# A change to a kernel

A Trainium2 kernel in raw Bass. Each change is traced through the code before it is run; then its result is given, and at the end why.

## The inputs

From the reference program:

~~~python
D_MODEL = 1024
BATCH = 1
SEQ = 256
DEPTH = 2
DN_HEADS = 8
DN_DK = 128
DN_DV = 128
DN_CONV = 4
DN_CHUNK = 64
SB_HEADS = 8
SB_DH = 64
SB_BLOCK = 128
D_FF = 3584
N_EXPERTS = 8
TOP_K = 2
MOE_BLOCK = 128
EPS = 1e-6
N_DENSE = (DEPTH + 1) // 2
N_MOE = DEPTH // 2
N_BRANCH = 2
DN_QK = DN_HEADS * DN_DK
DN_V = DN_HEADS * DN_DV
SB_W = SB_HEADS * SB_DH
_WIDTHS = (2 * DN_QK + DN_V, DN_V, DN_HEADS, DN_HEADS, SB_W, SB_W, SB_W, N_BRANCH * D_MODEL)
IN_COLS = sum(_WIDTHS)
SPLIT_AT = tuple(int(s) for s in np.cumsum(_WIDTHS)[:-1])
N_A_LAYERS = DEPTH // 2
N_B_LAYERS = DEPTH - N_A_LAYERS
D_FF_2 = 2816
RMS_EPS = 1e-6
S5_GROUP_CH = 16
S5_GROUPS = D_MODEL // S5_GROUP_CH
S5_STATE = 64
DT_MIN = 0.001
DT_MAX = 0.1
N_HEADS = 16
HEAD_DIM = D_MODEL // N_HEADS
N_KV_HEADS = 4
Q_PER_KV = N_HEADS // N_KV_HEADS
CMP_LEN = 32
CMP_STRIDE = 16
CMP_HIDDEN = 2 * HEAD_DIM
SEL_LEN = 64
SEL_TOPN = 8
WIN = 512
WIN_QB = 128
SEL_QB = 64
N_BRANCH_2 = 3
ATTN_SCALE = HEAD_DIM ** -0.5
def setup_inputs(seed=0):
    out = dict(first_inputs(seed))
    for name, value in second_inputs(seed + 1).items():
        if name != "x":
            out[name + "_2"] = value
    return out
def setup_inputs(seed=0):
    import zlib
    import numpy as np
    out = dict(_drawn_inputs(seed))
    spreads = {}
    factors = {'dn_out_norm': 4.417,
     'router_b': 4.964,
     'ffn1_norm_2': 4.886,
     'mix_norm_2': 6.028,
     'ffn2_norm_2': 5.365,
     's5_a_re_2': 64.0,
     's5_a_im_2': 2.705,
     's5_log_dt_2': 2.775,
     's5_b_re_2': 3.764,
     's5_b_im_2': 3.806,
     's5_c_re_2': 3.769,
     's5_c_im_2': 3.762,
     'kv_norm_2': 8.0,
     'k_norm_cmp_2': 36.566,
     'k_norm_slc_2': 8.0,
     'k_norm_win_2': 8.0,
     'cmp_pos_k_2': 8.0,
     'q_norm_2': 8.0,
     'cmp_pos_v_2': 8.0}
    for name, (base, spread) in spreads.items():
        noise = np.random.default_rng([zlib.crc32(name.encode()), seed]).standard_normal(out[name].shape)
        drawn = base * np.exp(spread * noise) if base else spread * noise
        out[name] = __import__('jax').numpy.asarray(drawn.astype(out[name].dtype))
    for name, factor in factors.items():
        out[name] = (out[name] * factor).astype(out[name].dtype)
    return out
~~~

## The kernel

This version passes the check below. Parts that the changes do not touch are left out, as marked.

~~~python
from contextlib import ExitStack
import concourse.bass as bass
from concourse import mybir
import numpy as np
F32 = mybir.dt.float32
U32 = mybir.dt.uint32
F32R = mybir.dt.float32r
ALU = mybir.AluOpType
ACT = mybir.ActivationFunctionType
AX = mybir.AxisListType.X
P = 128
TOK = 256
NT = TOK // P
D = 1024
KT = D // P
LAYERS = 2
HEADS = 8
FF1 = 3584
FF2 = 2816
EXPERTS = 8
BLK1 = FF1 // 256
BLK2 = FF2 // 256
STATES = 64
PAIRS = 32
QH = 16
NCMP = (TOK - 32) // 16 + 1
NEG = -1e30
EPS = 1e-6
RING = 6
UNIT = 2048
TWO_PI = 2 * np.pi
def columns(spec):
    at, out = 0, {}
    for name, width in spec:
        out[name] = at
        at += width
    out["width"] = at
    return out
CC = columns([("ident", 128), ("ones", 128), ("half_ones", 128), ("upper", 128), ("lower_strict", 128),
              ("key_after", 128), ("level0_lower", 128), ("level", 7 * 128), ("stick_mask", 384), ("iota", 8),
              ("cmp_add", NT * NCMP), ("cmp_mul", NT * NCMP), ("onehot", 511)])
PC = columns([("c", 8), ("ada_b", 96), ("norm_mix", 16), ("norm_ffn", 16), ("conv_w", 192), ("dn_out_norm", 2),
# ... lines 43 to 47 left out
UN = columns([("ada0", 24), ("ada1", 24), ("w_in0", 30), ("up0", 6), ("w_out0", 4), ("ffn", 3 * BLK1),
# ... lines 49 to 51 left out
NUNITS = UN["width"]
TOTAL = dict(
    norm_sq=1, norm_sum=1, norm_ln=1, norm_rs=1, norm_scaled=8, normed=8,
    ada_psum=4, ada_out=4,
    evac=30, conv_y=3, conv_out=3,
    ba=1,
    lvl_lt=6,
)
def program(nc, A):
    ctx = ExitStack()
    with ctx:
        def sb(name, cols, dt=F32):
            return ctx.enter_context(nc.sbuf_tensor(name, [P, cols], dt))
        sems = {}
        def sem(name):
            if name not in sems:
                sems[name] = ctx.enter_context(nc.semaphore(name))
            return sems[name]
        def at(name, count, stage=0, total=None):
            return sem(name), stage * (TOTAL[name] if total is None else total) + count
        with ExitStack() as plain:
            ring = [plain.enter_context(nc.sbuf_tensor(f"ring{r}", [P, UNIT], F32)) for r in range(RING)]
        ring_low = [sb(f"ring_low{r}", UNIT, F32R) for r in range(RING)]
        X = sb("x", KT * TOK)
        CON = sb("constants", CC["width"])
        PAR = sb("parameters", PC["width"])
        WORK = 28160
        HB, FSB, FGB = WORK, WORK + 2048, WORK + 3072
        with nc.sbuf_tensor("big", [P, WORK], F32) as BIG, nc.sbuf_tensor("tail", [P, 4096], F32) as TAIL:
            pass
        PARTS = sb("parts", WORK, F32R)
        TAIL_PARTS = sb("tail_parts", 4096, F32R)
        H = TAIL[:, 0:KT * TOK]
        FS = TAIL[:, 2048:3072]
        FG = TAIL[:, 3072:4096]
        RS = sb("inverse_rms", TOK)
        LNB = sb("log_mean_square", TOK)
        EPSB = sb("epsilon", 2)
        MOD = sb("modulation", 96)
        NSC = sb("norm_scale", 8)
        SM = sb("small", 1280)
        SMU = sb("small_idx", 32, U32)
        PS = ctx.enter_context(nc.psum_tensor("banks", [P, 8 * 512], F32))
        bank = [PS[:, b * 512:(b + 1) * 512] for b in range(8)]
        def view(t, off, dims, p0=0, pn=P):
            if t is BIG and off >= WORK:
                t, off = TAIL, off - WORK
            a = t if isinstance(t, bass.AP) else t[:, :]
            row = a.ap[0][0]
            return bass.AP(tensor=a.tensor, offset=a.offset + p0 * row + off, ap=[[row, pn]] + dims)
        def con(name, width=128, extra=0, p0=0, pn=P):
            return CON[p0:p0 + pn, CC[name] + extra:CC[name] + extra + width]
        def par(name, width, extra=0, p0=0, pn=P):
            return PAR[p0:p0 + pn, PC[name] + extra:PC[name] + extra + width]
        ident = con("ident")
# ... lines 107 to 109 left out
        PROJ, CONV, SC = 0, 15360, 21504
        Z_, SBQ, SBK, SBV, GATES = 24 * TOK, 32 * TOK, 36 * TOK, 40 * TOK, 44 * TOK
        SLOT = dict(A=0, B=2048, C=4096, D=SC, E=SC + 2048, F=SC + 4096)
        SQ0 = FSB
        EG, WT, ST = FSB, FGB, HB
        LTS, UBUF = (SLOT["A"], HB), SLOT["D"]
        OD, OSB = SLOT["E"], SLOT["F"]
        ZB, SP, VT = 0, 3072, SLOT["D"]
        GR, YE, YT, SELT, HG, YS = 0, 2048, 4096, 6144, 8192, 16384
        GD, HN, SEL, SELG, SLOTS = YE, YT, 24576, FSB, 26624
        ACC = 0
        GATE, MASK, PLACE, COUNT = 88, 104, 120, 136
        TC, TS, S5P, BBX, BBT, CX, PT1 = 0, 8192, 16384, 18432, 20480, 22528, 25600
        VR, VI, YR, YI, YB = 25600, 26624, BBX, BBX + 1024, S5P
        ROT = (VR, VI, FSB, FGB)
        KV, W1, SRC, KSQ, KRS, KT2 = 0, 3072, 11264, 13824, 14848, 15872
        KD, VN, BTAB, CB, BT, CP = 16896, 18944, 19968, 20352, 20832, 24928
        GT, KC, VC = 27700, 27800, 27864
        QB, OB, LG, PT, CPT = 0, 2048, 4096, 10240, HB
        def big(off, width, p0=0, pn=P):
            if off >= WORK:
                return TAIL[p0:p0 + pn, off - WORK:off - WORK + width]
            return BIG[p0:p0 + pn, off:off + width]
        def parts(off, width):
            if off >= WORK:
                return TAIL_PARTS[:, off - WORK:off - WORK + width]
            return PARTS[:, off:off + width]
        def w_high(room, n):
            return room[n % 2]
        def h_high(room):
            return room[2]
        ROOM = (18432, 20480, 22528)
        ROOM_S5 = (S5P, BBT, 26112)
        ROOM_KV = (3072, 5120, 7168)
        SPLITS, SPLIT_BLOCKS = {}, {}
# ... lines 145 to 149 left out
        INPUTS = {name: i for i, name in enumerate(SPLITS)}
        def unit_role(p):
            return (p % 2, p // 2) if p < 4 else (2, 0) if p == 4 else ((p - 5) % 3, 2 + (p - 5) // 3)
        def loop_rounds(blocks):
            return (blocks - 3) // 2
        tab_dram = A["tab"]
        HID = (6 * 512, 7 * 512 + 384)
        steps = {}
        def link(eng, name, ins):
            steps[name] = steps.get(name, 0) + 1
            ins.then_inc(sem(name), 1)
            eng.wait_ge(sem(name), steps[name])
        stage_no = {}
        def stage_end(eng, who):
            stage_no[who] = stage_no.get(who, 0) + 1
            eng.drain().then_inc(sem("stage_done"), 1)
            eng.wait_ge(sem("stage_done"), 4 * stage_no[who])
        stage = ctx.enter_context(nc.Block())
        @stage.sync
        def _(sp):
            sp.dma_start(PAR[:, :], A["par"]).then_inc(sem("inputs"), 16)
            for r in range(RING):
                sp.dma_start(ring[r][:, :], A["wall"][r]).then_inc(sem(f"loaded{r}"), 16)
            sp.dma_start(X[:, :], A["x"]).then_inc(sem("inputs"), 16)
            sp.dma_start(CON[:, :], A["con"]).then_inc(sem("inputs"), 16)
            whole = NUNITS // RING
            with sp.Fori(1, whole) as m:
                for r in range(RING):
                    sp.wait_ge(sem("unit_done"), m * RING + (r + 1 - RING))
                    sp.dma_start(ring[r][:, :], A["wall"][m * RING + r]).then_inc(sem(f"loaded{r}"), 16)
            for n in range(whole * RING, NUNITS):
                sp.wait_ge(sem("unit_done"), n - RING + 1)
                sp.dma_start(ring[n % RING][:, :], A["wall"][n]).then_inc(sem(f"loaded{n % RING}"), 16)
            sp.wait_ge(sem("result"), 1)
            sp.dma_start(A["out"], X[:, :]).then_inc(sem("stored"), 16)
            sp.wait_ge(sem("stored"), 16)
        @stage.tensor
        def _(pe):
            def arrived(n, more=0):
                pe.wait_ge(sem(f"loaded{n % RING}"), more * 16 + 16 * (n // RING + 1))
            def tile(n, k):
                return ring[n % RING][:, k * P:(k + 1) * P]
            def cols_unit(n, dst, kt=KT, tiles=2, src=H, rounds=0, width=TOK, src_off=0):
                arrived(n, rounds)
                for t in range(tiles):
                    for k in range(kt):
                        mm = pe.matmul(dst(t), tile(n, k * tiles + t),
                                       src[:, src_off + k * width:src_off + (k + 1) * width],
                                       start=(k == 0), stop=(k == kt - 1))
                mm.then_inc(sem("unit_done"), 1)
            def half(b, t):
                return bank[b][:, t * TOK:(t + 1) * TOK]
            def norm(i):
                pe.wait_ge(*at("norm_sq", 1, i))
                for t in range(KT):
                    mm = pe.matmul(half(7, 0), ones, big(SQ0 + t * TOK, TOK), start=(t == 0), stop=(t == KT - 1))
                mm.then_inc(sem("norm_sum"), 1)
                pe.wait_ge(*at("normed", 8, i))
            def ada(l):
                with pe.Fori(0, 4) as i:
                    for u in range(RING):
                        n = UN[f"ada{l}"] + u
                        pe.wait_ge(sem("weighted"), i * (RING * KT) + (n + 1) * KT)
                        for t in range(2):
                            for chain in range(2):
                                mm = pe.matmul(PS[:, bass.ds(i * 12 + (l * 48 + 2 * u + t), 1)],
                                               big(ACC + (2 * (u % 2) + chain) * TOK + t * P, P), ones[:, 0:1],
                                               start=(chain == 0), stop=(chain == 1))
                        mm.then_inc(sem("unit_done"), 1)
            def project(l):
                with pe.Fori(0, 5) as i:
                    for u in range(RING):
                        pe.wait_ge(sem("evac"), l * 30 + i * RING + u + 1)
                        cols_unit(UN[f"w_in{l}"] + u, lambda t: half(u, t), rounds=i)
                for n in range(NT):
                    for k in range(KT):
                        mm = pe.matmul(bank[6][:, n * 16:n * 16 + 16], H[:, k * TOK + n * P:k * TOK + (n + 1) * P],
                                       par("w_ba", 16, l * 128 + k * 16), start=(k == 0), stop=(k == KT - 1))
                mm.then_inc(sem("ba"), 1)
            def qkc(which, h, n):
                return big(CONV + (which * HEADS + h) * TOK + n * P, P)
            def delta(l):
# ... lines 232 to 244 left out
                for which in (1, 0):
                    for n in range(NT):
                        for h in range(HEADS):
                            b = 4 * (1 - which) + n * 2 + h // 4
                            mm = pe.matmul(bank[b][:, (h % 4) * P:(h % 4 + 1) * P], qkc(1, h, n), qkc(which, h, n),
                                           start=True, stop=True)
                    mm.then_inc(sem("kk"), 1)
                pe.wait_ge(*at("lmat", 1, l, 1))
                for c in range(16):
# ... lines 254 to 350 left out
            def combine(l):
                n = UN[f"up{l}"]
                for u in range(4):
                    cols_unit(n + u, lambda t: half(u, t), src=BIG, src_off=OD)
                for u in range(2):
                    cols_unit(n + 4 + u, lambda t: half(4 + 2 * u + t // 2, t % 2), kt=4, tiles=4, src=BIG, src_off=OSB)
                pe.wait_ge(*at("mixed", 1, l, 1))
                n = UN[f"w_out{l}"]
                for u in range(4):
                    cols_unit(n + u, lambda t: half(u, t), src=BIG, src_off=SLOT["D"])
                stage_end(pe, "pe")
            def up_all(n, par2, rounds=0):
                cols_unit(n, lambda t: half(2 * par2, t), rounds=rounds)
                cols_unit(n + 1, lambda t: half(2 * par2 + 1, t), rounds=rounds)
            def down_all(n, par2, first=False, rounds=0):
                arrived(n, rounds)
                for f in range(2):
                    for o in range(KT):
                        mm = pe.matmul(half(4 + o // 2, o % 2), ring[n % RING][:, (f * KT + o) * P:(f * KT + o + 1) * P],
                                       FG[:, par2 * 512 + f * TOK:par2 * 512 + (f + 1) * TOK],
                                       start=(first and f == 0 and o % 2 == 0), stop=True, skip_group_check=True)
                mm.then_inc(sem("unit_done"), 1)
            def up_slots(n, par2, rounds, e):
                for which in range(2):
                    arrived(n + which, rounds)
                    for t in range(2):
                        for k in range(KT):
                            mm = pe.matmul(bank[2 * par2 + which][:, t * P:(t + 1) * P], tile(n + which, k * 2 + t),
                                           BIG[:, bass.ds(e * 1024 + (HG + k * P), P)], start=(k == 0), stop=(k == KT - 1))
                    mm.then_inc(sem("unit_done"), 1)
            def down_slots(n, par2, first, rounds, e):
                arrived(n, rounds)
                for f in range(2):
                    for b in range(2):
                        mm = pe.matmul(bank[4 + b][:, :], FG[:, par2 * 512 + f * P:par2 * 512 + (f + 1) * P],
                                       ring[n % RING][:, f * 1024 + b * 512:f * 1024 + (b + 1) * 512],
                                       start=(first and f == 0), stop=True, skip_group_check=True)
                mm.then_inc(sem("unit_done"), 1)
            def product(o, high, low, in_high, in_low, start, stop, **kw):
                pe.matmul(o, high, in_high, start=start, stop=False, **kw)
                pe.matmul(o, high, in_low, start=False, stop=False, **kw)
                return pe.matmul(o, low, in_high, start=False, stop=stop, **kw)
# ... lines 393 to 435 left out
                def gated(count):
                    if isinstance(count, int) and count <= 0:
                        return
                    pe.wait_ge(sem("gated"), count)
# ... lines 440 to 541 left out
            def ffn2(name):
                nonlocal norms, done_blocks
                norm(norms)
                norms += 1
                ffn_split(name, BLK2, done_blocks, {"ffn1_0": ROOM_S5, "ffn1_1": ROOM_KV}.get(name, ROOM))
                done_blocks += BLK2
                if name != "ffn2_1":
                    stage_end(pe, "pe")
# ... lines 550 to 552 left out
            pe.wait_ge(sem("bb"), 1)
            for i in range(2):
                for k in range(KT):
                    mm = pe.transpose(bank[4 * i + k // 4][:, (k % 4) * P:(k % 4 + 1) * P], big(BBX + i * 1024 + k * P, P), ident)
            mm.then_inc(sem("bt_ps"), 1)
            pe.wait_ge(sem("bt"), 1)
            for k in range(KT + 1):
                if k < KT:
                    if k:
                        pe.wait_ge(sem("bu_read"), k)
                    for i in range(2):
                        for j in range(4):
                            mm = pe.matmul(half(j, i), BIG[32 * j:32 * j + 32, BBT + i * 1024 + k * P:BBT + i * 1024 + (k + 1) * P],
                                           H[32 * j:32 * j + 32, k * TOK:(k + 1) * TOK], start=True, stop=True)
                    mm.then_inc(sem("bu"), 1)
                if k:
                    kk = k - 1
                    pe.wait_ge(sem("rotated"), k)
                    if kk > 1:
                        pe.wait_ge(sem("y_out"), kk - 1)
                    for j in range(4):
                        pr = 4 * kk + j
                        for q, c in enumerate((0, 1, 2, 2)):
                            mm = pe.matmul(bank[4 + kk % 2][32 * j:32 * j + 32, 0:TOK], big(CX + c * 1024 + pr * 32, 32),
                                           big(ROT[q] + j * TOK, TOK), start=(q == 0), stop=(q == 3))
                    mm.then_inc(sem("y_ps"), 1)
            pe.wait_ge(sem("y_gelu"), 1)
            stage_end(pe, "pe")
            for u in range(4):
                cols_unit(UN["glu"] + u, lambda t: half(u, t), src=BIG, src_off=YB)
            stage_end(pe, "pe")
            ffn2("ffn2_0")
# ... lines 585 to 605 left out
            mm.then_inc(sem("bias_ps"), 1)
            pe.wait_ge(sem("w1_here"), 32)
            pe.wait_ge(sem("cmp_src"), 1)
            for i in range(2):
# ... lines 610 to 644 left out
            def qhead(h, n):
                p0 = 64 * (h % 2)
                return BIG[p0:p0 + 64, QB + (h // 2) * TOK + n * P:QB + (h // 2) * TOK + (n + 1) * P]
# ... lines 648 to 699 left out
        def _(ve):
            def lk(ins):
                link(ve, "vector_step", ins)
            def tt(out, a, b, op):
                return ve.tensor_tensor(out, a, b, op)
            def norm_v(i, scale_off, shift, dst=None, split=None, room=ROOM):
                dst = H if dst is None else dst
                tt(big(SQ0, 2048), X[:, :], X[:, :], ALU.mult).then_inc(sem("norm_sq"), 1)
                if split is not None:
                    w_low(UN[split], SPLITS[split] + 1, room)
                ve.wait_ge(*at("norm_rs", 1, i))
                for t in range(KT):
                    w = NSC[:, t:t + 1] if scale_off is None else par(scale_off[0], 1, scale_off[1] + t)
                    ve.scalar_tensor_tensor(dst[:, t * TOK:(t + 1) * TOK], X[:, t * TOK:(t + 1) * TOK], w, RS[:, :],
                                            ALU.mult, ALU.mult).then_inc(sem("norm_scaled" if shift else "normed"), 1)
            def w_low(n, count, room, i=0):
                ve.wait_ge(sem("w_high"), i * RING + count)
                r = n % RING
                tt(ring_low[r][:, :], ring[r][:, :], parts(w_high(room, n), UNIT).bitcast(F32), ALU.subtract)\
                    .then_inc(sem("w_low"), 1)
# ... lines 720 to 745 left out
            def ffn_loop(blocks, base, units0, expert=None, width=2 * TOK):
                b0 = base if expert is None else expert * blocks + base
                u0 = units0 if expert is None else expert * (3 * blocks) + units0
                def gate(par2, count, units):
                    ve.wait_ge(sem("silu"), count + 1)
                    ve.wait_ge(sem("unit_done"), units)
                    tt(FG[:, par2 * 512:par2 * 512 + width], FS[:, par2 * 512:par2 * 512 + width],
                       bank[2 * par2 + 1][:, 0:width], ALU.mult).then_inc(sem("gated"), 1)
# ... lines 754 to 764 left out
            def weigh(u, done, rounds):
                ve.wait_ge(sem(f"loaded{u}"), rounds * 16 + 16 * (done // RING + 1))
                if not (isinstance(rounds, int) and done < 2):
                    ve.wait_ge(sem("unit_done"), rounds * RING + (done - 1))
                for k in range(KT):
                    acc = big(ACC + (2 * (u % 2) + k % 2) * TOK, TOK)
                    w = ring[u][:, k * TOK:(k + 1) * TOK]
                    if k < 2:
                        ve.tensor_scalar(acc, w, SM[:, k:k + 1], None, ALU.mult).then_inc(sem("weighted"), 1)
                    else:
                        ve.wait_ge(sem("weighted"), rounds * (RING * KT) + (done * KT + k - 1))
                        ve.scalar_tensor_tensor(acc, w, SM[:, k:k + 1], acc, ALU.mult, ALU.add).then_inc(sem("weighted"), 1)
# ... lines 777 to 784 left out
            norms = 0
            def mod(l, part, t=0, w=8):
                return MOD[:, l * 48 + part * 8 + t:l * 48 + part * 8 + t + w]
            for l in range(LAYERS):
# ... lines 789 to 807 left out
                stage_end(ve, "ve")
                tt(big(SLOT["D"], 4096), big(CONV, 4096), big(CONV, 4096), ALU.mult).then_inc(sem("qk_sq"), 1)
                ve.wait_ge(*at("beta_exp", 1, l, 1))
                lk(ve.tensor_scalar(SM[:, 0:16], SM[:, 0:16], 1.0, None, ALU.add))
# ... lines 812 to 820 left out
                ve.wait_ge(*at("qk_rs", 1, l, 1))
                tt(big(CONV, 4096), big(CONV, 4096), big(SLOT["D"], 4096), ALU.mult).then_inc(sem("qk_normed"), 1)
                ve.wait_ge(*at("cum", 1, l, 1))
                lk(ve.tensor_copy(SM[:, 80:112], bank[4][:, 0:32]))
# ... lines 825 to 837 left out
                stage_end(ve, "ve")
                ve.wait_ge(*at("kk", 1, l, 2))
                for c in range(16):
                    ins = ve.scalar_tensor_tensor(big(SLOT["D"] + c * P, P), bank[c // 4][:, (c % 4) * P:(c % 4 + 1) * P],
                                                  SM[:, c:c + 1], big(SLOT["C"] + c * P, P), ALU.mult, ALU.mult)
                lk(ins)
                ve.nop().then_inc(sem("lmat"), 1)
                ve.wait_ge(*at("kk", 2, l, 2))
                for b in range(4):
                    tt(big(SLOT["B"] + b * 512, 512), bank[4 + b][:, :], big(SLOT["B"] + b * 512, 512), ALU.mult)
# ... lines 848 to 876 left out
                lk(ve.tensor_copy(big(SLOT["A"], 512), bank[0][:, :]))
                lk(ve.tensor_copy(big(SLOT["A"] + 512, 512), bank[1][:, :]))
# ... lines 879 to 884 left out
                lk(ve.tensor_copy(big(SLOT["A"] + 1024, 512), bank[6][:, :]))
                lk(ve.tensor_copy(big(SLOT["A"] + 1536, 512), bank[7][:, :]))
# ... lines 887 to 995 left out
                def dense_expert(e):
                    ffn_loop(BLK1, BLK1, UN["moe"], e)
                    ve.wait_ge(sem("unit_done"), e * (3 * BLK1) + (UN["moe"] + 3 * BLK1))
                    for b in range(4):
                        g = BIG[:, bass.ds(e * TOK + GR, TOK)]
                        for t in range(2):
                            ins = tt(big(YT + b * 512 + t * TOK, TOK), bank[4 + b][:, t * TOK:(t + 1) * TOK], g, ALU.mult)
                    ins.then_inc(sem("expert_out"), 1)
                    ve.wait_ge(sem("expert_out"), e + 2)
                    tt(big(YE, 2048), big(YE, 2048), big(YT, 2048), ALU.add).then_inc(sem("expert_sum"), 1)
# ... lines 1006 to 1048 left out
            PH, RN = 256, 512
# ... lines 1050 to 1060 left out
            PI = 3.1415925
# ... lines 1062 to 1087 left out
                def src(i):
                    return view(BIG, S5P + i * 512, [[16, 32], [1, 16]], p0, 64)
                def bc(off):
                    return view(SM, off, [[1, 32], [0, 16]], p0, 64)
                def dst(off):
                    return view(BIG, off + 16 * g, [[32, 32], [1, 16]], p0, 64)
# ... lines 1094 to 1108 left out
            ve.wait_ge(sem("bt_ps"), 1)
            for b in range(4):
                ins = ve.tensor_copy(big(BBT + b * 512, 512), bank[(0, 1, 4, 5)[b]][:, :])
            lk(ins)
            ve.nop().then_inc(sem("bt"), 1)
            ve.wait_ge(sem("tables"), 1)
            for k in range(KT):
                ve.wait_ge(sem("bu"), k + 1)
                vr, vi, t1, t2 = VR, VI, YR, YI
                if k:
                    ve.wait_ge(sem("rotated"), k)
                    ve.wait_ge(sem("y_ps"), k)
                pairs = [[TOK, 4], [1, TOK]]
                c, s = view(BIG, TC + k * 1024, pairs), view(BIG, TS + k * 1024, pairs)
                re, im = view(PS, 0, [[512, 4], [1, TOK]]), view(PS, TOK, [[512, 4], [1, TOK]])
                tt(view(BIG, vr, pairs), re, c, ALU.mult)
                tt(view(BIG, t1, pairs), im, s, ALU.mult)
                tt(view(BIG, vi, pairs), im, c, ALU.mult)
                tt(view(BIG, t2, pairs), re, s, ALU.mult).then_inc(sem("bu_read"), 1)
                ve.wait_ge(sem("bu_read"), k + 1)
                lk(tt(big(vr, 1024), big(vr, 1024), big(t1, 1024), ALU.add))
                lk(tt(big(vi, 1024), big(vi, 1024), big(t2, 1024), ALU.subtract))
                for j in range(4):
                    m = view(SM, 32 + 4 * k + j, [[0, TOK]])
                    ve.tensor_tensor_scan(big(YR + j * TOK, TOK), m, big(vr + j * TOK, TOK), 0.0, ALU.mult, ALU.add)
                    ins = ve.tensor_tensor_scan(big(YI + j * TOK, TOK), m, big(vi + j * TOK, TOK), 0.0, ALU.mult, ALU.add)
                ins.then_inc(sem("scanned"), 1)
                if k:
                    kk = k - 1
                    ve.wait_ge(sem("y_ps"), k)
                    ve.scalar_tensor_tensor(big(YB + kk * TOK, TOK), H[:, kk * TOK:(kk + 1) * TOK], par("s5_d", 1, kk),
                                            bank[4 + kk % 2][:, 0:TOK], ALU.mult, ALU.add).then_inc(sem("y_out"), 1)
            ve.wait_ge(sem("y_ps"), KT)
            kk = KT - 1
            ve.scalar_tensor_tensor(big(YB + kk * TOK, TOK), H[:, kk * TOK:(kk + 1) * TOK], par("s5_d", 1, kk),
                                    bank[4 + kk % 2][:, 0:TOK], ALU.mult, ALU.add).then_inc(sem("y_out"), 1)
            stage_end(ve, "ve")
            ve.wait_ge(sem("glu_sig"), 4)
            lk(tt(big(SLOT["D"], 2048), big(SLOT["D"], 2048), big(YB, 2048), ALU.mult))
            tt(X[:, :], X[:, :], big(SLOT["D"], 2048), ALU.add)
            stage_end(ve, "ve")
            ffn2("ffn2_0", 0)
            norm_v(norms, ("kv_norm", 0), False)
            norms += 1
            for u in range(6):
                ve.wait_ge(sem("unit_done"), UN["kv"] + u + 1)
                ve.tensor_copy(big(KV + u * 512, 512), bank[u][:, :])
            stage_end(ve, "ve")
# ... lines 1157 to 1167 left out
            def refine(y, m, t):
                lk(tt(t, y, y, ALU.mult))
                lk(tt(t, t, m, ALU.mult))
                lk(ve.tensor_scalar(t, t, -0.5, 1.5, ALU.mult, ALU.add))
                lk(tt(y, y, t, ALU.mult))
# ... lines 1173 to 1213 left out
            stage_end(ve, "ve")
            tt(big(PT, 2048), big(QB, 2048), big(QB, 2048), ALU.mult).then_inc(sem("q_sq"), 1)
            ve.wait_ge(sem("gate_exp"), 1)
            lk(ve.tensor_scalar(big(GT, 96), big(GT, 96), 1.0, None, ALU.add))
# ... lines 1218 to 1227 left out
            W_ = QH * NCMP
# ... lines 1229 to 1253 left out
            for br in range(2):
# ... lines 1255 to 1276 left out
                for h in range(QH):
                    ve.wait_ge(sem("pt_ps"), br * 16 + h + 1)
                    ve.tensor_copy(big(PT + h * 384, 384), bank[h % 8][:, 0:384]).then_inc(sem("pt_out"), 1)
                ve.wait_ge(sem("o_branch"), br + 1)
                for b in range(4):
# ... lines 1282 to 1292 left out
        def _(se):
            act = se.activation
            def lk(ins):
                link(se, "scalar_step", ins)
            def w_hi(n, room, i=0):
                se.wait_ge(sem(f"loaded{n % RING}"), i * 16 + 16 * (n // RING + 1))
                se.wait_ge(sem("unit_done"), i * RING + (n - 1))
                act(parts(w_high(room, n), UNIT), ring[n % RING][:, :], ACT.Copy).then_inc(sem("w_high"), 1)
            def ffn_split_s(name, blocks, base, room):
                n, b0 = UN[name], SPLIT_BLOCKS[name]
                def step(p, i=0):
# ... lines 1304 to 1312 left out
                    if which == 1:
                        se.wait_ge(sem("gated"), i * 2 + (base + b + 1))
                        act(parts(FSB + g, 512), FG[:, g:g + 512], ACT.Copy).then_inc(sem("g_high"), 1)
                act(parts(h_high(room), 2048), H, ACT.Copy).then_inc(sem("h_high"), 1)
                for p in range(5):
# ... lines 1318 to 1323 left out
            def norm_s(i, shift=None, split=None, room=ROOM):
# ... lines 1325 to 1332 left out
                if shift is not None:
                    l, part = shift
                    for t in range(KT):
                        se.wait_ge(sem("norm_scaled"), counts["scaled"] + t + 1)
                        act(H[:, t * TOK:(t + 1) * TOK], H[:, t * TOK:(t + 1) * TOK], ACT.Identity,
                            bias=MOD[:, l * 48 + part * 8 + t:l * 48 + part * 8 + t + 1]).then_inc(sem("normed"), 1)
                    counts["scaled"] += KT
            counts = {"scaled": 0}
# ... lines 1341 to 1343 left out
                def silu(par2, count, units):
                    se.wait_ge(sem("unit_done"), units)
                    c = count - 1
                    if not (isinstance(c, int) and c <= 0):
                        se.wait_ge(sem("gated"), c)
                    act(FS[:, par2 * 512:par2 * 512 + width], bank[2 * par2][:, 0:width], ACT.Silu).then_inc(sem("silu"), 1)
# ... lines 1350 to 1359 left out
            se.wait_ge(sem("inputs"), 48)
            act(SM[:, 0:8], par("c", 8), ACT.Silu).then_inc(sem("c_act"), 1)
            se.nop().then_inc(sem("evac"), 6)
            stage_end(se, "se")
            norms = 0
            for l in range(LAYERS):
                norm_s(norms, (l, 0))
                norms += 1
                with se.Fori(0, 2) as i:
                    for u in range(RING):
                        se.wait_ge(sem("unit_done"), i * RING + (UN[f"w_in{l}"] + u + 1))
                        act(BIG[:, bass.ds(i * 3072 + (PROJ + u * 512), 512)], bank[u][:, :], ACT.Copy).then_inc(sem("evac"), 1)
                with se.Fori(0, 3) as i:
                    for u in range(RING):
                        se.wait_ge(sem("unit_done"), i * RING + (UN[f"w_in{l}"] + 12 + u + 1))
                        act(BIG[:, bass.ds(i * 3072 + (PROJ + 6144 + u * 512), 512)], bank[u][:, :], ACT.Copy).then_inc(sem("evac"), 1)
                    se.wait_ge(sem("conv_tap"), i * 4 + (l * 12 + 4))
                    c = BIG[:, bass.ds(i * 2048 + CONV, 2048)]
# ... lines 1378 to 1475 left out
            def ffn2(name):
                nonlocal norms, done_blocks
                room = {"ffn1_0": ROOM_S5, "ffn1_1": ROOM_KV}.get(name, ROOM)
                norm_s(norms, split=name, room=room)
                se.wait_ge(*at("normed", 8, norms))
                norms += 1
                ffn_split_s(name, BLK2, done_blocks, room)
                done_blocks += BLK2
                if name != "ffn2_1":
                    stage_end(se, "se")
            act(SM[:, 0:32], par("log_dt", 32), ACT.Exp).then_inc(sem("s5_dt"), 1)
            se.wait_ge(sem("s5_mag_arg"), 1)
            lk(act(SM[:, 32:64], SM[:, 32:64], ACT.Exp))
# ... lines 1489 to 1493 left out
            norms += 1
            se.wait_ge(sem("y_out"), KT)
            act(big(YB, 2048), big(YB, 2048), ACT.Gelu_apprx_tanh).then_inc(sem("y_gelu"), 1)
            stage_end(se, "se")
            for u in range(4):
# ... lines 1499 to 1509 left out
            for br, t0 in enumerate((4, 8)):
                for g in range(4):
                    s0 = 64 * (g % 2)
                    for d0 in (0, 64):
                        se.dma_start(BIG[d0:d0 + 64, KD + br * 1024 + g * TOK:KD + br * 1024 + (g + 1) * TOK],
                                     BIG[s0:s0 + 64, KV + (t0 + g // 2) * TOK:KV + (t0 + g // 2 + 1) * TOK]).then_inc(sem("k_dup"), 16)
            se.wait_ge(sem("bias_tab"), 1)
            se.dma_start(tab_dram, BIG[0:QH, BTAB:BTAB + 384]).then_inc(sem("tab_out"), 16)
# ... lines 1518 to 1540 left out
            lk(act(big(PT + 2048, 2048), big(PT, 2048), ACT.Ln))
            act(big(PT + 2048, 2048), big(PT + 2048, 2048), ACT.Exp, scale=-0.5).then_inc(sem("q_rs"), 1)
            stage_end(se, "se")
            se.wait_ge(sem("cmp_arg"), 1)
            act(big(CP, 2 * QH * NCMP), big(CP, 2 * QH * NCMP), ACT.Exp).then_inc(sem("cmp_exp"), 1)
            stage_end(se, "se")
            stage_end(se, "se")
# ... lines 1548 to 1557 left out
            stage_end(se, "se")
            ffn2("ffn2_1")
        @stage.gpsimd
        def _(po):
            def lk(ins):
                link(po, "pool_step", ins)
            po.memset(EPSB[:, 0:1], EPS)
            po.memset(EPSB[:, 1:2], float(-0.5 * np.log(P))).then_inc(sem("eps_set"), 1)
            po.wait_ge(sem("inputs"), 48)
            stage_end(po, "po")
            for l in range(LAYERS):
                stage_end(po, "po")
                stage_end(po, "po")
                stage_end(po, "po")
                for s in range(6):
                    if s >= 2:
                        po.wait_ge(*at("level_u", 4 * (s - 1), l, 24))
                    for q in range(4):
                        po.tensor_tensor(view(BIG, LTS[s % 2] + q * 512, [[P, 4], [1, P]]), view(BIG, SLOT["C"] + q * 512, [[P, 4], [1, P]]),
                                         view(CON, CC["level"] + (s + 1) * P, [[0, 4], [1, P]]), ALU.mult).then_inc(sem("level_mask"), 1)
                stage_end(po, "po")
                stage_end(po, "po")
                stage_end(po, "po")
                stage_end(po, "po")
                stage_end(po, "po")
                if l == 0:
                    stage_end(po, "po")
            stage_end(po, "po")
            for e in range(EXPERTS):
                po.memset(big(YS + e * 1024, 1024), 0.0)
            stage_end(po, "po")
            stage_end(po, "po")
            stage_end(po, "po")
            stage_end(po, "po")
            for i, name in enumerate(("b_re", "b_im", "c_re", "c_im")):
                po.dma_start(big(S5P + i * 512, 512), A[name]).then_inc(sem("s5_here"), 16)
            for q in range(4):
                po.memset(view(BIG, TC + q * 2048, [[TOK, 8], [1, 1]]), 1.0)
                ins = po.memset(view(BIG, TS + q * 2048, [[TOK, 8], [1, 1]]), 0.0)
            lk(ins)
            po.wait_ge(sem("s5_trig"), 1)
            for q in range(4):
                c0, s0 = TC + q * 2048, TS + q * 2048
                for k in range(8):
                    n = 2 ** k
                    for p0 in range(0, n, 64):
                        w = min(n, 64)
                        def old(b):
                            return view(BIG, b + p0, [[TOK, 8], [1, w]])
                        def new(b):
                            return view(BIG, b + n + p0, [[TOK, 8], [1, w]])
# ... lines 1609 to 1612 left out
                        po.tensor_tensor(new(s0), old(s0), cw, ALU.mult)
                        lk(po.tensor_tensor(t1, old(s0), sw, ALU.mult))
                        lk(po.tensor_tensor(new(c0), new(c0), t1, ALU.subtract))
                        lk(po.tensor_tensor(t1, old(c0), sw, ALU.mult))
                        lk(po.tensor_tensor(new(s0), new(s0), t1, ALU.add))
            po.nop().then_inc(sem("tables"), 1)
            stage_end(po, "po")
            for k in range(KT):
                po.wait_ge(sem("scanned"), k + 1)
                c, s = big(TC + k * 1024, 1024), big(TS + k * 1024, 1024)
                po.tensor_tensor(big(ROT[0], 1024), c, big(YR, 1024), ALU.mult)
                po.tensor_tensor(big(ROT[1], 1024), s, big(YI, 1024), ALU.mult)
                po.tensor_tensor(big(ROT[2], 1024), s, big(YR, 1024), ALU.mult)
                lk(po.tensor_tensor(big(ROT[3], 1024), c, big(YI, 1024), ALU.mult))
                po.nop().then_inc(sem("rotated"), 1)
            stage_end(po, "po")
            stage_end(po, "po")
            stage_end(po, "po")
            for i, name in enumerate(("w1_k", "w1_v")):
                po.dma_start(big(W1 + i * 4096, 4096), A[name]).then_inc(sem("w1_here"), 16)
            stage_end(po, "po")
            stage_end(po, "po")
            stage_end(po, "po")
            stage_end(po, "po")
            stage_end(po, "po")
            stage_end(po, "po")
            stage_end(po, "po")
            stage_end(po, "po")
            stage_end(po, "po")
            stage_end(po, "po")
def laid_out(inputs):
    a = {k: np.asarray(v) for k, v in inputs.items()}
    def cols(w, kt=KT, tiles=2):
        k, n = w.shape
        return w.reshape(kt, P, n // (tiles * P), tiles * P).transpose(2, 1, 0, 3).reshape(-1, P, UNIT)
    def rows(w):
        return w.reshape(w.shape[0] // 256, 2, P, D).transpose(0, 2, 1, 3).reshape(-1, P, UNIT)
    def swiglu(w1, w3, w2):
        u1, u3, u2 = cols(w1), cols(w3), rows(w2)
        n = len(u1)
        out = [u1[0], u3[0]]
        for b in range(1, n):
            out += [u1[b], u3[b], u2[b - 1]]
        return out + [u2[n - 1]]
    wall = np.empty((NUNITS, P, UNIT), np.float32)
    at = 0
    def put(units):
        nonlocal at
        for u in units:
            wall[at] = u
            at += 1
# ... lines 1664 to 1677 left out
    def ffn2(i, l):
        w = a[f"ffn{i}_w_in_2"][l]
        put(swiglu(w[:, :FF2], w[:, FF2:], a[f"ffn{i}_w_out_2"][l]))
# ... lines 1681 to 1689 left out
    def chan(v):
        return v.reshape(-1, P).T
    def narrow(w):
        return w.reshape(KT, P, -1).transpose(1, 0, 2).reshape(P, -1)
    def spread(v):
        return np.broadcast_to(v, (P, v.size))
    def twice(v):
        return np.concatenate([v, v], 0)
    def by_state(v):
        return v.reshape(PAIRS, P).T
    def by_state3(v):
        return np.ascontiguousarray(v.reshape(PAIRS, P, 16).transpose(1, 0, 2).reshape(P, 512))
    par = np.zeros((P, PC["width"]), np.float32)
    def small(name, v):
        par[:v.shape[0], PC[name]:PC[name] + v.shape[1]] = v
# ... lines 1705 to 1730 left out
    small("rel_bias", a["rel_bias_2"])
    def first(w):
        return np.ascontiguousarray(twice(w.transpose(1, 0, 2).reshape(64, -1)))
    return {
# ... lines 1735 to 1743 left out
    def put(name, v, extra=0):
        con[:v.shape[0], CC[name] + extra:CC[name] + extra + v.shape[1]] = v
# ... lines 1746 to 1762 left out
    dist = np.arange(TOK)
    far = np.log(np.maximum(dist, 1).astype(np.float32) / np.float32(16)) / np.float32(np.log(128 / 16))
    bucket = np.where(dist < 16, dist, np.minimum(16 + (far * 16).astype(np.int32), 31))
    onehot = (np.arange(32)[:, None] == bucket[None, :]).astype(np.float32)
    put("onehot", onehot, 255)
    return con
def build(nc):
    A = {}
    for name, shape in (("wall", (NUNITS, P, UNIT)), ("par", (P, PC["width"])), ("con", (P, CC["width"])), ("x", (P, 2048)),
                        ("b_re", (P, 512)), ("b_im", (P, 512)), ("c_re", (P, 512)), ("c_im", (P, 512)),
                        ("w1_k", (P, 4096)), ("w1_v", (P, 4096))):
        A[name] = nc.dram_tensor(f"in_{name}", shape, F32, kind="ExternalInput").ap()
    A["tab"] = nc.dram_tensor("bias_table", (QH, 384), F32, kind="Internal").ap()
    A["out"] = nc.dram_tensor("out", (P, 2048), F32, kind="ExternalOutput").ap()
    program(nc, A)
def kernel(**inputs):
    import concourse.bacc as _bacc
    from concourse.bass_utils import run_bass_kernel_spmd as _run
    nc = _bacc.Bacc("TRN2", target_bir_lowering=False, num_devices=1)
    arrays = {f"in_{k}": v for k, v in laid_out(inputs).items()}
    build(nc)
    r = _run(nc, [arrays], core_ids=[0])
    got = np.asarray(r.results[0]["out"])
    return np.ascontiguousarray(got.reshape(P, KT, TOK).transpose(2, 1, 0).reshape(1, TOK, D))
~~~

## The check

Each version is built for the chip and then run in the instruction-level simulator with its race detector on. The run must end, and the outputs must be finite and agree with the reference within bounds. A version can fail by a data race, a semaphore race, a deadlock, NaN or inf, wrong values, a read of memory that it has not written, or a refusal by the build. The simulator fills memory that was never written with NaN and refuses most reads of bytes that still belong to an earlier tile. The race detector takes semaphore waits and drains, with what follows from them, as order. Queue order serves between TensorE's matmuls and transposes, except in the row-tile case below; on another engine it does not order a compute instruction's write after an earlier compute instruction's read, whatever the distance. It also counts as data races, when nothing orders them, two engines on one PSUM bank and 32-partition quadrant, reads included; two matmuls from different row tiles of one tiling mode into one bank and quadrant; and two Pool instructions in which different Q7 cores both read or both write the same 16 partitions, the cores being counted from each operand's start partition. A wait on an engine's compute instruction covers its earlier compute instructions. Most reads of SBUF or PSUM bytes last written under another tensor's name are refused, padding included.

## Change 1, to the kernel above

~~~diff
--- before.py
+++ after.py
@@ -57,7 +57,7 @@
     ba=1,
     lvl_lt=6,
 )
-def program(nc, A):
+def program(nc, A, DEBUG=None):
     ctx = ExitStack()
     with ctx:
         def sb(name, cols, dt=F32):
@@ -121,7 +121,8 @@
         GATE, MASK, PLACE, COUNT = 88, 104, 120, 136
         TC, TS, S5P, BBX, BBT, CX, PT1 = 0, 8192, 16384, 18432, 20480, 22528, 25600
         VR, VI, YR, YI, YB = 25600, 26624, BBX, BBX + 1024, S5P
-        ROT = (VR, VI, FSB, FGB)
+        def rot(k):
+            return (TC + (k - 1) * 1024, TS + (k - 1) * 1024, FSB, FGB) if k else (YB, YB + 1024, FSB, FGB)
         KV, W1, SRC, KSQ, KRS, KT2 = 0, 3072, 11264, 13824, 14848, 15872
         KD, VN, BTAB, CB, BT, CP = 16896, 18944, 19968, 20352, 20832, 24928
         GT, KC, VC = 27700, 27800, 27864
@@ -556,7 +557,7 @@
                     mm = pe.transpose(bank[4 * i + k // 4][:, (k % 4) * P:(k % 4 + 1) * P], big(BBX + i * 1024 + k * P, P), ident)
             mm.then_inc(sem("bt_ps"), 1)
             pe.wait_ge(sem("bt"), 1)
-            for k in range(KT + 1):
+            for k in range(KT + 2):
                 if k < KT:
                     if k:
                         pe.wait_ge(sem("bu_read"), k)
@@ -565,16 +566,16 @@
                             mm = pe.matmul(half(j, i), BIG[32 * j:32 * j + 32, BBT + i * 1024 + k * P:BBT + i * 1024 + (k + 1) * P],
                                            H[32 * j:32 * j + 32, k * TOK:(k + 1) * TOK], start=True, stop=True)
                     mm.then_inc(sem("bu"), 1)
-                if k:
-                    kk = k - 1
-                    pe.wait_ge(sem("rotated"), k)
+                if k > 1:
+                    kk = k - 2
+                    pe.wait_ge(sem("rotated"), kk + 1)
                     if kk > 1:
                         pe.wait_ge(sem("y_out"), kk - 1)
                     for j in range(4):
                         pr = 4 * kk + j
                         for q, c in enumerate((0, 1, 2, 2)):
                             mm = pe.matmul(bank[4 + kk % 2][32 * j:32 * j + 32, 0:TOK], big(CX + c * 1024 + pr * 32, 32),
-                                           big(ROT[q] + j * TOK, TOK), start=(q == 0), stop=(q == 3))
+                                           big(rot(kk)[q] + j * TOK, TOK), start=(q == 0), stop=(q == 3))
                     mm.then_inc(sem("y_ps"), 1)
             pe.wait_ge(sem("y_gelu"), 1)
             stage_end(pe, "pe")
@@ -1112,12 +1113,19 @@
             lk(ins)
             ve.nop().then_inc(sem("bt"), 1)
             ve.wait_ge(sem("tables"), 1)
+            def s5_out(k):
+                ve.wait_ge(sem("y_ps"), k + 1)
+                ve.scalar_tensor_tensor(big(YB + k * TOK, TOK), H[:, k * TOK:(k + 1) * TOK], par("s5_d", 1, k),
+                                        bank[4 + k % 2][:, 0:TOK], ALU.mult, ALU.add).then_inc(sem("y_out"), 1)
             for k in range(KT):
                 ve.wait_ge(sem("bu"), k + 1)
-                vr, vi, t1, t2 = VR, VI, YR, YI
-                if k:
+                vr, vi = VR, VI
+                t1, t2 = (YR, YI) if k < 3 else rot(k - 2)[:2]
+                if 0 < k < 3:
                     ve.wait_ge(sem("rotated"), k)
-                    ve.wait_ge(sem("y_ps"), k)
+                if k >= 3:
+                    ve.wait_ge(sem("y_ps"), k - 1)
+                    ve.wait_ge(sem("scanned"), k)
                 pairs = [[TOK, 4], [1, TOK]]
                 c, s = view(BIG, TC + k * 1024, pairs), view(BIG, TS + k * 1024, pairs)
                 re, im = view(PS, 0, [[512, 4], [1, TOK]]), view(PS, TOK, [[512, 4], [1, TOK]])
@@ -1128,20 +1136,17 @@
                 ve.wait_ge(sem("bu_read"), k + 1)
                 lk(tt(big(vr, 1024), big(vr, 1024), big(t1, 1024), ALU.add))
                 lk(tt(big(vi, 1024), big(vi, 1024), big(t2, 1024), ALU.subtract))
+                if k > 1:
+                    s5_out(k - 2)
+                if k >= 3:
+                    ve.wait_ge(sem("rotated"), k)
                 for j in range(4):
                     m = view(SM, 32 + 4 * k + j, [[0, TOK]])
                     ve.tensor_tensor_scan(big(YR + j * TOK, TOK), m, big(vr + j * TOK, TOK), 0.0, ALU.mult, ALU.add)
                     ins = ve.tensor_tensor_scan(big(YI + j * TOK, TOK), m, big(vi + j * TOK, TOK), 0.0, ALU.mult, ALU.add)
                 ins.then_inc(sem("scanned"), 1)
-                if k:
-                    kk = k - 1
-                    ve.wait_ge(sem("y_ps"), k)
-                    ve.scalar_tensor_tensor(big(YB + kk * TOK, TOK), H[:, kk * TOK:(kk + 1) * TOK], par("s5_d", 1, kk),
-                                            bank[4 + kk % 2][:, 0:TOK], ALU.mult, ALU.add).then_inc(sem("y_out"), 1)
-            ve.wait_ge(sem("y_ps"), KT)
-            kk = KT - 1
-            ve.scalar_tensor_tensor(big(YB + kk * TOK, TOK), H[:, kk * TOK:(kk + 1) * TOK], par("s5_d", 1, kk),
-                                    bank[4 + kk % 2][:, 0:TOK], ALU.mult, ALU.add).then_inc(sem("y_out"), 1)
+            s5_out(KT - 2)
+            s5_out(KT - 1)
             stage_end(ve, "ve")
             ve.wait_ge(sem("glu_sig"), 4)
             lk(tt(big(SLOT["D"], 2048), big(SLOT["D"], 2048), big(YB, 2048), ALU.mult))
@@ -1561,12 +1566,22 @@
         def _(po):
             def lk(ins):
                 link(po, "pool_step", ins)
+            def dump(name, ap):
+                if DEBUG is not None:
+                    n = DEBUG["n"] = DEBUG.get("n", 0) + 1
+                    d = nc.dram_tensor("dbg_" + name, list(ap.shape), F32, kind="ExternalOutput").ap()
+                    po.dma_start(d, ap).then_inc(sem("dbg"), 16)
+                    po.wait_ge(sem("dbg"), 16 * n)
             po.memset(EPSB[:, 0:1], EPS)
             po.memset(EPSB[:, 1:2], float(-0.5 * np.log(P))).then_inc(sem("eps_set"), 1)
             po.wait_ge(sem("inputs"), 48)
             stage_end(po, "po")
+            dump("mod", MOD[:, :])
             for l in range(LAYERS):
                 stage_end(po, "po")
+                dump(f"h{l}", H[:, :])
+                dump(f"proj{l}", big(PROJ, 15360))
+                dump(f"conv{l}", big(CONV, 6144))
                 stage_end(po, "po")
                 stage_end(po, "po")
                 for s in range(6):
@@ -1576,19 +1591,27 @@
                         po.tensor_tensor(view(BIG, LTS[s % 2] + q * 512, [[P, 4], [1, P]]), view(BIG, SLOT["C"] + q * 512, [[P, 4], [1, P]]),
                                          view(CON, CC["level"] + (s + 1) * P, [[0, 4], [1, P]]), ALU.mult).then_inc(sem("level_mask"), 1)
                 stage_end(po, "po")
+                dump(f"tt{l}", big(SLOT["F"], 2048))
                 stage_end(po, "po")
                 stage_end(po, "po")
+                dump(f"od{l}", big(OD, 2048))
                 stage_end(po, "po")
+                dump(f"osb{l}", big(OSB, 1024))
                 stage_end(po, "po")
+                dump(f"xmix{l}", X[:, :])
                 if l == 0:
                     stage_end(po, "po")
-            stage_end(po, "po")
+                    dump("xffn0", X[:, :])
+            stage_end(po, "po")
+            dump("gate", big(GR, 2048))
             for e in range(EXPERTS):
                 po.memset(big(YS + e * 1024, 1024), 0.0)
             stage_end(po, "po")
             stage_end(po, "po")
             stage_end(po, "po")
-            stage_end(po, "po")
+            dump("xffn1", X[:, :])
+            stage_end(po, "po")
+            dump("first", X[:, :])
             for i, name in enumerate(("b_re", "b_im", "c_re", "c_im")):
                 po.dma_start(big(S5P + i * 512, 512), A[name]).then_inc(sem("s5_here"), 16)
             for q in range(4):
@@ -1617,29 +1640,48 @@
                         lk(po.tensor_tensor(new(s0), new(s0), t1, ALU.add))
             po.nop().then_inc(sem("tables"), 1)
             stage_end(po, "po")
+            dump("s_ffn1_0", X[:, :])
             for k in range(KT):
                 po.wait_ge(sem("scanned"), k + 1)
                 c, s = big(TC + k * 1024, 1024), big(TS + k * 1024, 1024)
-                po.tensor_tensor(big(ROT[0], 1024), c, big(YR, 1024), ALU.mult)
-                po.tensor_tensor(big(ROT[1], 1024), s, big(YI, 1024), ALU.mult)
-                po.tensor_tensor(big(ROT[2], 1024), s, big(YR, 1024), ALU.mult)
-                lk(po.tensor_tensor(big(ROT[3], 1024), c, big(YI, 1024), ALU.mult))
+                to = rot(k)
+                po.tensor_tensor(big(to[0], 1024), c, big(YR, 1024), ALU.mult)
+                po.tensor_tensor(big(to[1], 1024), s, big(YI, 1024), ALU.mult)
+                if k:
+                    po.wait_ge(sem("y_ps"), k)
+                po.tensor_tensor(big(to[2], 1024), s, big(YR, 1024), ALU.mult)
+                lk(po.tensor_tensor(big(to[3], 1024), c, big(YI, 1024), ALU.mult))
                 po.nop().then_inc(sem("rotated"), 1)
             stage_end(po, "po")
-            stage_end(po, "po")
-            stage_end(po, "po")
+            dump("s5y", big(YB, 2048))
+            stage_end(po, "po")
+            dump("s_mix0", X[:, :])
+            stage_end(po, "po")
+            dump("s_ffn2_0", X[:, :])
             for i, name in enumerate(("w1_k", "w1_v")):
                 po.dma_start(big(W1 + i * 4096, 4096), A[name]).then_inc(sem("w1_here"), 16)
             stage_end(po, "po")
-            stage_end(po, "po")
-            stage_end(po, "po")
-            stage_end(po, "po")
-            stage_end(po, "po")
-            stage_end(po, "po")
-            stage_end(po, "po")
-            stage_end(po, "po")
-            stage_end(po, "po")
-            stage_end(po, "po")
+            dump("kv", big(KV, 3072))
+            stage_end(po, "po")
+            dump("kc", big(KC, 60))
+            dump("vc", BIG[0:15, VC:VC + 256])
+            dump("kd", big(KD, 2048))
+            dump("bt", big(BT, 4096))
+            dump("cb", big(CB, 480))
+            stage_end(po, "po")
+            stage_end(po, "po")
+            stage_end(po, "po")
+            dump("q", big(QB, 2048))
+            stage_end(po, "po")
+            dump("cp", big(CP, 480))
+            stage_end(po, "po")
+            stage_end(po, "po")
+            dump("pt0", big(PT, 6144))
+            dump("ob0", big(OB, 2048))
+            stage_end(po, "po")
+            dump("ob", big(OB, 2048))
+            stage_end(po, "po")
+            dump("s_mix1", X[:, :])
 def laid_out(inputs):
     a = {k: np.asarray(v) for k, v in inputs.items()}
     def cols(w, kt=KT, tiles=2):
@@ -1766,7 +1808,7 @@
     onehot = (np.arange(32)[:, None] == bucket[None, :]).astype(np.float32)
     put("onehot", onehot, 255)
     return con
-def build(nc):
+def build(nc, DEBUG=None):
     A = {}
     for name, shape in (("wall", (NUNITS, P, UNIT)), ("par", (P, PC["width"])), ("con", (P, CC["width"])), ("x", (P, 2048)),
                         ("b_re", (P, 512)), ("b_im", (P, 512)), ("c_re", (P, 512)), ("c_im", (P, 512)),
@@ -1774,7 +1816,7 @@
         A[name] = nc.dram_tensor(f"in_{name}", shape, F32, kind="ExternalInput").ap()
     A["tab"] = nc.dram_tensor("bias_table", (QH, 384), F32, kind="Internal").ap()
     A["out"] = nc.dram_tensor("out", (P, 2048), F32, kind="ExternalOutput").ap()
-    program(nc, A)
+    program(nc, A, DEBUG)
 def kernel(**inputs):
     import concourse.bacc as _bacc
     from concourse.bass_utils import run_bass_kernel_spmd as _run
~~~

### Trace

1. The hunks in order.
 - `program`, `build`: a new `DEBUG=None` argument.
 - `ROT` becomes `rot(k)`. For k=0 it gives YB 16384, YB+1024 17408, FSB, FGB. For k>=1 it gives TC+(k-1)*1024, TS+(k-1)*1024, FSB, FGB.
 - TensorE: the S5 loop runs `range(KT + 2)`, and the y product lags by two (`kk = k - 2`). It touches banks 4/5, `rotated`, `y_out`, `y_ps`.
 - VectorE: `s5_out(k)` is added; temporaries t1, t2 are YR, YI for k<3 and `rot(k - 2)[:2]` after; the waits on `rotated`, `y_ps` move, and one on `scanned` is added.
 - Pool: `dump` calls between stage ends; the rotation writes `rot(k)` and gains a wait on `y_ps`.

2. Dumps. `if DEBUG is not None` guards the counter, the DRAM tensor and the semaphore, and `kernel` calls `build(nc)`, so no instruction comes from them. Their arguments are still evaluated. `big(CONV, 6144)` ends at 21504, `big(SLOT["F"], 2048)` at 27648, `BIG[0:15, VC:VC + 256]` at 28120, `big(BT, 4096)` at 24928, all within 28160. `H[:, :]` slices an AP. These only build views.

3. Pool stage ends, since a lost one would hang everyone. Per layer there were 3, the mask loop, 5, and one more for l=0. The new text has 1+2, the loop, then 1+2+1+1 = 5, and the l=0 one. After the layers: 1, memsets, then 4; new 1, then 3+1. After the rotation loop: 3; new 1+1+1. After the w1 DMAs: 10; new 1+1+3+1+2+1+1 = 10. Equal.

4. Addresses of `rot`. rot(0) covers 16384..18431, which stops at BBX=YR=18432. rot(7) is TC+6144..7167 and TS+6144..7167, inside the tables. CX ends at 22528+3072=25600, below VR. All operands are fp32 in SBUF under BIG or TAIL, legal for Pool, VectorE and as moving operands.

5. Does Pool overwrite S5P too early at k=0? The printed readers of S5P (`src(i)`) are VectorE views. Pool writes after `po.wait_ge(sem("scanned"), 1)`, an increment from a VectorE instruction later than those reads, which covers them. The split weights in ROOM_S5 belong to ffn1_0, closed by a stage end before this loop. Part of the lines around is left out; the printed accesses are ordered.

6. Does Pool overwrite table blocks still needed? At Pool k it reads block k and writes block k-1.
 - k=1: block 0 was read by VectorE step 0 and by Pool step 0. `scanned` >= 2 comes after VectorE step 0, and Pool's own reads finish before the `lk` wait at the end of its step 0.
 - k=4: block 3 was read by VectorE step 3; `scanned` >= 5 covers that.
 - k=7: block 6, the same way with `scanned` >= 8. VectorE step k+1 meanwhile reads block k+1, which Pool k does not write.

7. FSB and FGB are single copies, and TensorE now lags. Pool k waits `y_ps` >= k before `to[2]`. TensorE reaches k after product kk=k-1, the last reader of these. Pool's earlier write there is closed by `lk`. The first two multiplies before that wait go to rot(k)[0:2], which product k-1 does not read: for k=1, TC+0 against YB. The reuse is guarded.

8. VectorE temporaries. k=0: YR, YI, whose BBX contents were transposed before `bt_ps`, awaited above. k=1: `rotated` >= 1, so Pool 0 has read YR/YI. k=2: `rotated` >= 2. k=3: t1=TC+0, t2=TS+0. Pool 1 wrote them, TensorE product kk=1 read them; the wait is `y_ps` >= 2, reached by kk=1. k=7: block 4 = rot(5), wait `y_ps` >= 6, reached by kk=5. Pool at that moment may be in step 6, writing block 5 and reading block 6. No overlap.

9. VR/VI: the old waits on `rotated` and `y_ps` ordered their reuse. For k>=3 `ve.wait_ge(sem("scanned"), k)` waits for the last scan of step k-1, whose increment covers all eight scans that read VR/VI. For k=1,2, `rotated` >= k follows from `scanned` >= k. Pool and TensorE no longer touch VR/VI. The products reach the adds through `bu_read` >= k+1, and both adds are linked before the scans.

10. YR/YI at the scans. For k>=3 the added wait `rotated` >= k stands before the scans. Pool k-1 read YR/YI before its linked nop, so the overwrite is ordered. For k<3 that wait stood at the top of the step. Also `to[2]` reads YR late, after `y_ps`, but still before `rotated` rises.

11. YB results against rot(0). `s5_out(0)` runs at VectorE step 2 and writes 16384..16639 after `y_ps` >= 1. Product 0 is then done with all of rot(0), so `s5_out(0)` to `s5_out(7)` may fill 16384..18431. The eight outputs cover all 2048 columns before Gelu's `y_out` >= 8, so no rotated leftovers reach it.

12. Banks 4/5. Product kk=2 goes to bank 4 after `y_out` >= 1, so `s5_out(0)` has read it. kk=7 goes to bank 5 after `y_out` >= 6, so `s5_out(5)` has read it. The reader of kk waits `y_ps` >= kk+1. The transpose contents of banks 4/5 were copied before `bt`. Banks 0-3: bu for k waits `bu_read` >= k, whose instruction is the last of the four reads. Row tile j stays in bank j, so tiles do not share a bank.

13. Can the longer lag deadlock? First trips:
 - TensorE k=0 gives bu=1; VectorE 0 gives bu_read=1, scanned=1; Pool 0 has no `y_ps` wait and gives rotated=1.
 - TensorE k=1 gives bu=2; VectorE 1 gives bu_read=2, scanned=2; Pool 1 stops at `y_ps` >= 1.
 - TensorE k=2: bu_read >= 2, bu=3, then rotated >= 1, y_ps=1. Pool 1 gives rotated=2. VectorE 2 passes; `s5_out(0)` needs y_ps 1; scanned=3.
 - TensorE k=3: bu=4, rotated >= 2, y_ps=2. VectorE 3 passes; Pool 2 (y_ps >= 2) gives rotated=3, so the scans go.
 - Middle, VectorE 5: needs bu=6, y_ps=4 (kk=3: rotated 4, y_out 2). y_out=2 came at VectorE 3, rotated=4 from Pool 3 with y_ps 3. Then rotated=5 from Pool 4 with y_ps 4. Available.
 - End: VectorE 7 gives y_out=6, scanned=8. TensorE k=8, kk=6: rotated 7, y_out 5, y_ps=7. Pool 7 gives rotated=8. TensorE k=9, kk=7: y_out 6, y_ps=8. `s5_out(6)` and `s5_out(7)` finish with y_out=8. No cycle.

14. Values. Four products still pair CX blocks 0,1,2,2 with c·YR, s·YI, s·YR, c·YI; the block for kk is read from the same `rot(kk)` Pool wrote. The table values at VectorE k are block k, unmodified until Pool k+1. Increment totals of `y_ps`, `rotated`, `scanned`, `y_out` remain 8 each, so later waits such as Gelu's match.

15. Weighing. The riskiest access is VectorE's temporary in a consumed rotation block; `ve.wait_ge(sem("y_ps"), k - 1)` closes it. Next is Pool's early use of YB, closed by `scanned` on the printed lines. No fault was found; what is left is a hidden reader of S5P or another use of `ROT` in unprinted lines. A pass is the likely result.

Verdict before the run: it passes the check (chance of passing: 92 in 100).

### Result

The version passed the check.

## Why change 1 passed

A near version failed with a data race:

~~~text
RaceCondition: Single-core race (core 0)
WRITE(big) without proper synchronization with prior op READ(big) which is DVE instruction #1424, but this WRITE is only synchronized with DVE instructions through #1422.
Prior Instruction I-10982 : DVE TensorScalarPtr out=[dt.float32@big_set+18432:[[28160, 128], [1, 256]]] in=[dt.float32@small_set+40:[[1280, 128], [0, 256]], 0, dt.float32@big_set+25600:[[28160, 128], [1, 256]]] op0=AluOpType.mult reverse0=False op1=AluOpType.add reverse1=False apply_transpose=False is_tensor_scalar_addr=False is_scalar_tensor_tensor=True is_tensor_tensor_scan=True negate_second_output=False 
[cut]
~~~

From that version to this one:

~~~diff
--- before.py
+++ after.py
@@ -1126,4 +1126,5 @@
                 if k >= 3:
                     ve.wait_ge(sem("y_ps"), k - 1)
+                    ve.wait_ge(sem("scanned"), k)
                 pairs = [[TOK, 4], [1, TOK]]
                 c, s = view(BIG, TC + k * 1024, pairs), view(BIG, TS + k * 1024, pairs)
~~~

The easiest break is the reuse of VR by VectorE. The change takes VR and VI out of the rotation outputs and, for `k >= 3`, moves `ve.wait_ge(sem("rotated"), k)` down to just before the scans. At the top of step k, after the unchanged wait on `bu`, only `ve.wait_ge(sem("y_ps"), k - 1)` and `ve.wait_ge(sem("scanned"), k)` remain.

The near version lacks the second. Its message names a scan that reads offset 25600 (VR), writes 18432 (YR) and takes its factor from `small` offset 40. With `32 + 4 * k + j` that is k=2, j=0. The unnamed WRITE is likely step 3's `tt(view(BIG, vr, pairs), re, c, ALU.mult)`. `y_ps` >= 2 leads back to `rotated` >= 2, which means only the scans of steps 0 and 1. In step 2 VectorE's own linked waits end at the subtract, likely #1422. `s5_out(0)` and then the scan, #1424, follow it, and in the near version no wait before that WRITE covers the scan.

`scanned` >= 3 is raised by the last scan of step 2. A wait on it covers the seven scans before it too. In steps 1 and 2 `rotated` >= k implies this. The deciding rule is the stated check: queue order on VectorE does not order a write after an earlier read. The before-kernel had `rotated` >= k at the top of every step after the first.

On a chip. No chip run of this version is shown, and a pass in the simulator leaves that open.

The trace in hindsight. The forecast was right. Step 9 decided it: it names `ve.wait_ge(sem("scanned"), k)` as what orders VR/VI reuse, which is exactly the line the near version lacks.

Step 15 ranked the temporaries in consumed rotation blocks as riskiest, while the near run shows VR/VI as the close call; step 9 had already closed that one.

Step 5's account of the ROOM_S5 stage end and hidden S5P readers rested partly on left-out lines. The pass settles those doubts for the checker, along with step 15's other possible use of `ROT`. The trace named no second fault.

To carry over. When a software pipeline gains lag and a cross-engine wait is moved later or replaced, recheck each buffer that the old wait protected only indirectly, including one now written and read by a single VectorE queue. Find a wait, direct or through other engines, on a semaphore raised by its last read or by a later compute instruction of the reading engine, or an explicit drain.
